# A change to a kernel

A Trainium2 kernel in Tile. Each change is traced through the code before it is run; then its result is given, and at the end why.

## The inputs

From the reference program:

~~~python
D_MODEL = 1024
BATCH = 1
SEQ = 1024
DEPTH = 1
CHUNK = 64
HEAD_DIM = 64
M_HEADS = 4
R_HEADS = 6
W_HEADS = 6
M_WIDTH = M_HEADS * HEAD_DIM
R_WIDTH = R_HEADS * HEAD_DIM
W_WIDTH = W_HEADS * HEAD_DIM
MIX_WIDTH = M_WIDTH + R_WIDTH + W_WIDTH
CONV_WIDTH = 4
W_LORA = 64
A_LORA = 64
G_LORA = 128
D_FF = -(-8 * D_MODEL // (3 * 256)) * 256
M_COLS = 4 * M_WIDTH + 2 * M_HEADS
R_COLS = 4 * R_WIDTH
W_COLS = 3 * W_WIDTH + W_LORA + A_LORA + G_LORA
P_COLS = M_COLS + R_COLS + W_COLS
RMS_EPS = 1e-6
HEAD_LN_EPS = 1e-5
RWKV_LN_EPS = 64e-5
ROPE_BASE = 10000.0
M_INIT = -1e30
kernel_name = "hybrid_mlstm_retention_rwkv7_trunk"
_first_inputs = setup_inputs
_narrow_inputs = setup_inputs
~~~

The reference program's inputs, by name, type and shape:

~~~text
x: float32 [1, 1024, 1024]
w_in: float32 [1, 1024, 3976]
ln1_g: float32 [1, 1024]
ln2_g: float32 [1, 1024]
lnf_g: float32 [1024]
m_conv: float32 [1, 4, 512]
m_b_i: float32 [1, 4]
m_b_f: float32 [1, 4]
m_ln_g: float32 [1, 256]
rw_mu: float32 [1, 1408]
rw_w0: float32 [1, 384]
rw_w_up: float32 [1, 64, 384]
rw_a0: float32 [1, 384]
rw_a_up: float32 [1, 64, 384]
rw_g_up: float32 [1, 128, 384]
rw_k_k: float32 [1, 384]
rw_k_a: float32 [1, 384]
rw_r_k: float32 [1, 384]
rw_ln_g: float32 [1, 384]
rw_ln_b: float32 [1, 384]
w_out: float32 [1, 1024, 1024]
w_gate: float32 [1, 1024, 2816]
w_up: float32 [1, 1024, 2816]
w_down: float32 [1, 2816, 1024]
~~~

## The kernel

This version passes the check below. Parts that the changes do not touch are left out, as marked.

~~~python
import math
from contextlib import ExitStack, nullcontext
from itertools import chain
import numpy as np
import concourse.bass as bass
import concourse.tile as tile
from concourse import mybir
from concourse._compat import with_exitstack
F32 = mybir.dt.float32
F32R = mybir.dt.float32r
AF = mybir.ActivationFunctionType
ALU = mybir.AluOpType
# ... lines 13 to 15 left out
P = 128
T = 1024
D = 1024
HF = 512
KT = 8
DH = 64
NC64 = 16
D_FF = 2816
FT = D_FF // P
# ... lines 25 to 45 left out
@with_exitstack
def trunk_kernel(ctx: ExitStack, tc: tile.TileContext, a: dict, out: bass.AP):
    nc = tc.nc
    V, S, G, PE, SY = nc.vector, nc.scalar, nc.gpsimd, nc.tensor, nc.sync
    const = ctx.enter_context(tc.tile_pool(name="const", bufs=1))
    act = ctx.enter_context(tc.tile_pool(name="act", bufs=4))
    dram = ctx.enter_context(tc.tile_pool(name="dram", bufs=1, space=DRAM))
    WRAW, WHL = 3, 4
    wp = ctx.enter_context(tc.tile_pool(name="wp", bufs=1))
    ev = ctx.enter_context(tc.tile_pool(name="ev", bufs=4))
    ps_a = ctx.enter_context(tc.tile_pool(name="ps_a", bufs=3, space=PSUM))
    ps_m = ctx.enter_context(tc.tile_pool(name="ps_m", bufs=3, space=PSUM))
    ps_c = ctx.enter_context(tc.tile_pool(name="ps_c", bufs=2, space=PSUM))
    def acc_tile():
        return ps_a.tile([P, HF], F32, name="acc", tag="acc")
    def misc_tile():
        return ps_m.tile([P, HF], F32, name="misc", tag="misc")
    def chain_tile():
        return ps_c.tile([P, HF], F32, name="chain", tag="chain")
    vec = const.tile([P, NVEC], F32, name="vec")
    SY.dma_start(out=vec, in_=a["vec"])
    def vc(name, i=0):
        lo = VEC[name][0] + i
        return vec[:, lo:lo + 1]
    def cc(name):
        lo, hi = CST[name]
        return cst[:, lo:hi]
    def split_hi(hi, src, scale=1.0):
# ... lines 74 to 84 stand in the diff
        split_hi(hi, raw)
        split_lo(lo, raw, hi, eng)
        return [(hi[:, j, :], lo[:, j, :]) for j in range(hi.shape[1])]
    def split_parts(parts, eng=None):
        return [w for p in parts for w in w_split(p, eng)]
    def load_w(src, eng=None):
        return split_parts([w_part(src[:, k:k + 4]) for k in (0, 4)], eng)
    def three(ps, w, xh, xl, ks=range(KT)):
        for k in ks:
            hi, lo = w[k]
            PE.matmul(ps, lhsT=hi, rhs=xh[:, k, :], start=(k == 0), stop=False)
            PE.matmul(ps, lhsT=hi, rhs=xl[:, k, :], start=False, stop=False)
            dense[0] = PE.matmul(ps, lhsT=lo, rhs=xh[:, k, :], start=False, stop=(k == KT - 1)).ins
    clock, events = [10.0], {}
# ... lines 99 to 104 stand in the diff
        live = [[0.0, None, g] for g in gens + sharing]
        holder = None
        while live:
            ready = [math.inf if (holder and s is not holder and s[2] in sharing) else
                     max(s[0], events.get(s[1], math.inf)) if s[1] else s[0] for s in live]
            clock[0] = max(clock[0], min(ready))
            s = next(s for s, r in zip(live, ready) if r <= clock[0])
            with nullcontext() if s[2] in sharing or dense[0] is None else tc.issue_after(dense[0]):
                got = next(s[2], None)
            if s is holder:
                holder = None
            if got is None:
                live.remove(s)
            elif isinstance(got, str):
                s[0], s[1] = clock[0], got
            else:
                clock[0] += got[0]
                s[0], s[1] = clock[0] + got[1], None
                if len(got) == 3:
                    holder = s
    QUARTERS = (range(0, 2), range(2, 4), range(4, 6), range(6, 8))
    PART, TOK = 6 * 0.23, 12 * 0.47e-3
    def rms_stats(pool, acc, ntt, tag, dst):
        ps = misc_tile()
        for t in range(ntt):
            for j, s in enumerate(acc):
                PE.matmul(ps[:, t:t + 1], lhsT=s[:, t * P:(t + 1) * P], rhs=ones1, start=(j == 0), stop=(j == len(acc) - 1))
        ms = pool.tile([P, KT], F32, name="ms", tag=f"ms{tag}")
# ... lines 133 to 138 left out
    two = (0, 1)
    ym_dram = [dram.tile([HF, 256], F32, name=f"ym_dram{h}", tag=f"ym_dram{h}") for h in two]
    yw_dram = [dram.tile([2, P, HF], F32, name=f"yw_dram{h}", tag=f"yw_dram{h}") for h in two]
    gate_dram = [dram.tile([6, P, HF], F32, name=f"gate_dram{h}", tag=f"gate_dram{h}") for h in two]
    add_dram = [dram.tile([3, P, HF], F32, name=f"add_dram{h}", tag=f"add_dram{h}") for h in two]
    mqk_dram = [dram.tile([4, P, HF], F32, name=f"mqk_dram{h}", tag=f"mqk_dram{h}") for h in two]
    v_dram = [dram.tile([HF, 2048], F32, name=f"v_dram{h}", tag=f"v_dram{h}") for h in two]
# ... lines 146 to 150 left out
    def rows_of(q):
        return slice(q * 64, (q + 1) * 64)
    big = ctx.enter_context(tc.tile_pool(name="big", bufs=2))
    ph1 = ctx.enter_context(ExitStack())
    sb = ph1.enter_context(tc.tile_pool(name="sb", bufs=1, reuse_waits="tile"))
    at = ph1.enter_context(tc.tile_pool(name="at", bufs=1, reuse_waits="tile"))
    NT = 9
    LAT, CHAIN, INV, ATT, NORM, MIX = (1.2, 1.6), 3.4, 28.0, 4.0, 4.0, 1.6
    def tmp(shape=None, name="t"):
        t = sb.tile([P, 520], F32, name=name, tag="t", bufs=NT)
        if shape is None:
            return t[:, 0:HF]
        n = int(np.prod(shape[1:]))
        v = t[:shape[0], 0:n]
        if len(shape) == 3:
            v = v.rearrange("p (a b) -> p a b", b=shape[2])
        return v
    def etmp(n=HF, name="e"):
        return ev.tile([P, 516], F32, name=name, tag="ev")[:, 0:n]
    xh, xl = zip(*([act.tile([P, KT, HF], F32R, name="act", tag="act") for _ in two] for _ in two))
    raw = [big.tile([P, KT, HF], F32, name="x_raw", tag="E") for _ in two]
    cst = const.tile([P, NCST], F32, name="cst")
    def load_x(h, k, n=2):
        SY.dma_start(out=raw[h][:, k:k + n], in_=a["xT"][:, k:k + n, h * HF:(h + 1) * HF])
# ... lines 175 to 183 left out
    SY.dma_start(out=cst, in_=a["cst"])
    first += [w_cm(2), [sb.tile([P, KT, P], F32, name="first_w", tag="kb")]]
    SY.dma_start(out=first[2][0], in_=a["w_cm"][5])
# ... lines 187 to 192 left out
    S.activation(ones1, neghalf[:, 0:1], AF.Copy, scale=-2.0)
# ... lines 194 to 199 left out
    hw0 = const.tile([P, 3], F32, name="hw0")
    V.tensor_scalar(hw0, vec[:, VEC["w0"][0]:VEC["w0"][1]], 0.5, None, ALU.mult)
    ha0 = const.tile([P, 3], F32, name="ha0")
    V.tensor_scalar(ha0, vec[:, VEC["a0"][0]:VEC["a0"][1]], 0.5, None, ALU.mult)
    up = sb.tile([P, 384], F32, name="up", tag="up")
    SY.dma_start(out=up, in_=a["wa_up"])
    sums = [[tmp(name="sqa") for _ in two] for _ in two]
    def split_x(h, k):
        xt, hi = raw[h][:, k, :], xh[h][:, k, :]
        S.activation(hi, xt, AF.Copy, scale=vc("ln1_g", k))
        V.scalar_tensor_tensor(xl[h][:, k, :], in0=xt, scalar=vc("ln1_g", k), in1=hi.bitcast(F32),
                               op0=ALU.mult, op1=ALU.subtract)
    def square_x(h, k):
        xt, acc = raw[h][:, k, :], sums[h][k % 2]
        sq = tmp(name="sq") if k > 1 else acc
# ... lines 215 to 229 left out
    def scale_x():
        h = len(scaled)
        scaled.append(h)
        rms_stats(sb, sums[h], 4, "a", rstd[:, 4 * h:4 * h + 4])
        ps = misc_tile()
        rms_expand(ps, rstd, 4 * h, 4)
        S.copy(out=RS[:, h * HF:(h + 1) * HF], in_=ps)
# ... lines 237 to 248 left out
    w_hi, w_lo = (sb.tile([P, KT, P], F32R, name="first_hl", tag="X", bufs=2) for _ in two)
# ... lines 250 to 252 left out
    def proj(*tiles, ws=None, between=iter(())):
        ws = ws or [load_w(a["w_cm"][idx], V) for idx, _ in tiles]
        for h in range(2):
            for (idx, done), w in zip(tiles, ws):
# ... lines 257 to 263 left out
                yield (PART, 0.0, True) if h == 0 or w is not ws[-1] else (PART, 0.0)
# ... lines 265 to 268 left out
    carries = sb.tile([P, 11], F32, name="carry", tag="carry")
    def shift_mix(idx, alloc_p, alloc_m, done):
        carry = carries[:, idx:idx + 1]
        def mix(h, ps):
# ... lines 273 to 281 left out
            S.activation(m, p[:, 1:HF + 1], AF.Copy, scale=omu[:, idx:idx + 1])
# ... lines 283 to 286 left out
    def take_wa(h, m):
        S.activation(m[0:64, :], m[0:64, :], AF.Tanh)
        wa.append(m)
    rkv = {}
    def rwkv_proj():
        rp = lambda: tmp((P, HF + 1), "rp")
        tiles = [shift_mix(0, rp, lambda: sb.tile([P, HF], F32, name="wa", tag="wa", bufs=2), take_wa)]
        for i in range(3):
            if i:
                yield f"taken{i - 1}"
            for n, j in (("r", 2), ("k", 5), ("v", 8)):
                def take(h, m, n=n, i=i):
                    rkv[n, i, h] = m
                    if n == "v":
                        signal(f"rkv{i}{h}", 1.5)
                tiles.append(shift_mix(j + i, rp, tmp, take))
            if i == 0:
                yield from proj(*tiles[:3], ws=first, between=x_steps())
                tiles = tiles[3:]
            for tile_ in tiles:
                yield from proj(tile_)
            tiles = []
    c3 = lambda z: z.rearrange("p (c t) -> p c t", t=64)
    hv, hv_E = {}, {}
    def rwkv_prep():
        for i in range(3):
            for h in range(2):
                yield f"rkv{i}{h}"
                if i:
                    yield f"chain{i - 1}{h}"
                yield from rwkv_half(i, h, *(rkv[n, i, h] for n in "rkv"))
    def rwkv_half(i, h, r, k, v):
        ch = slice(i * P, (i + 1) * P)
        pa = misc_tile()
        PE.matmul(pa, lhsT=up[64:128, ch], rhs=wa[h][64:128, :], start=True, stop=True)
        pw = misc_tile()
# ... lines 323 to 328 stand in the diff
        S.activation(t1, kk, AF.Square)
        pn = misc_tile()
        for t in range(4):
            PE.matmul(pn[:, 2 * t:2 * t + 2], lhsT=t1[:, t * P:(t + 1) * P], rhs=cc("ind"), start=True, stop=True)
        rn = sb.tile([P, 8], F32, name="rn", tag="rn")
        V.tensor_scalar(rn, pn[:, 0:8], 1e-24, None, ALU.max)
        G.tensor_tensor(rn, rn, neghalf[:, 0:8], ALU.pow)
        yield 2.6, 4.0
        S.activation(t1, th, AF.Identity, scale=hka[:, i:i + 1], bias=oka[:, i:i + 1])
        V.tensor_tensor(k, k, t1, ALU.mult)
        V.scalar_tensor_tensor(t1, in0=r, scalar=vc("r_k", i), in1=k, op0=ALU.mult, op1=ALU.mult)
        pb = misc_tile()
        PE.matmul(pb, lhsT=cc("bones"), rhs=t1, start=True, stop=True)
        V.tensor_tensor(t1, pb, v, ALU.mult)
        S.activation(t1, t1, AF.Identity, bias=vc("ln_b", i))
        SY.dma_start(out=add_dram[h][i], in_=t1)
        X = sb.tile([P, 8, 2, 64], F32, name="X", tag="X", bufs=2)
        pt = misc_tile()
        for t in range(4):
            PE.matmul(pt[:, t * P:(t + 1) * P], lhsT=v[:, t * P:(t + 1) * P], rhs=cc("center"), start=True, stop=True)
        p4 = pt.rearrange("p (t q d) -> p t q d", t=4, q=2)
        S.copy(out=X[64:128, 1::2, 0, :], in_=p4[64:128, :, 0, :])
# ... lines 351 to 358 stand in the diff
        er = tmp((P, 8, 65), "er")
        G.memset(er[:, :, 0:1], 1.0)
        S.activation(er[:, :, 1:65], c3(cs), AF.Exp, scale=-EDEC)
        ek = cs
        S.activation(ek, cs, AF.Exp, scale=EDEC)
        if h:
            signal(f"taken{i}", 3.0)
        yield 2.0, 6.0
        pe = misc_tile()
        for t in range(4):
            for q in range(2):
                PE.matmul(pe[rows_of(q), t * P:(t + 1) * P],
                          lhsT=rn[:, 2 * t + q:2 * t + q + 1].broadcast_to([P, 64]), rhs=ident,
                          start=True, stop=True)
        V.tensor_tensor(kk, kk, pe, ALU.mult)
        V.tensor_scalar(th, th, -0.5, -0.5, ALU.mult, ALU.add)
        V.tensor_tensor(th, th, kk, ALU.mult)
        E = big.tile([P, 8, 2, 256], F32, name="E", tag="E")
        kb = sb.tile([P, 8, 2, 64], F32, name="kb", tag="kb")
        for q in range(2):
            rows = rows_of(q)
            V.tensor_tensor(kb[rows, :, q, :], c3(th)[rows], c3(ek)[rows], ALU.mult)
            V.tensor_tensor(kb[rows, :, 1 - q, :], c3(k)[rows], c3(ek)[rows], ALU.mult)
            V.tensor_tensor(E[rows, :, q, 128:192], c3(kk)[rows], er[rows, :, 0:64], ALU.mult)
            G.tensor_tensor(E[rows, :, q, 192:256], c3(r)[rows], er[rows, :, 1:65], ALU.mult)
# ... lines 384 to 394 stand in the diff
                msk = cc("mask_k").unsqueeze(1).broadcast_to([P, 4, 64])
                V.tensor_tensor(E[orow, cs4, q, 192:256], g4[rows, :, 0:64], msk[rows], ALU.mult)
                V.tensor_tensor(E[orow, cs4, q, 128:192], g4[orow, :, 0:64], msk[orow], ALU.mult)
                V.tensor_tensor(E[:, cs4, q, 64:128], g4[:, :, 64:128],
                                cc("mask_r").unsqueeze(1).broadcast_to([P, 4, 64]), ALU.mult)
        dl = sb.tile([P, 8], F32, name="dl", tag="dl", bufs=3)
        G.tensor_copy(dl, er[:, :, 64])
        inv = rwkv_inverse_issue(i, h, E)
        hv_E[i, h] = E, inv
        signal(f"ab{i}{h}", 3.0)
        yield 2.2, 4.0
        V.tensor_tensor(kb, kb, er[:, :, 64:65].unsqueeze(3).broadcast_to([P, 8, 2, 64]), ALU.mult)
        for c0 in range(0, 8, 4):
            pt = misc_tile()
            for c in range(4):
                PE.transpose(out=pt[:, c * P:(c + 1) * P], in_=kb[:, c0 + c, :, :].rearrange("p a t -> p (a t)"),
                             identity=ident)
            S.copy(out=E[:, c0:c0 + 4, :, 0:64], in_=pt.rearrange("p (c q d) -> p c q d", c=4, q=2))
        hv[i, h] = dict(E=E, X=X, dl=dl)
        signal(f"prep{i}{h}", 1.0)
        yield 1.0, 1.0
    blk = lambda q, b: slice((1 - q) * 64 + b * 32, (1 - q) * 64 + b * 32 + 32)
    col = lambda b: slice(192 + b * 32, 224 + b * 32)
    lane = lambda g: slice(32 * g, 32 * g + 32)
    def rwkv_inverse_issue(i, h, E):
        ab_d = dram.tile([2, 2, 8, 32, 32], F32, name="ab_d", tag=f"ab_d{i}{h}")
        for q in range(2):
            for b in range(2):
                SY.dma_start(out=ab_d[b, q].rearrange("c s t -> s c t"), in_=E[blk(q, b), :, q, col(b)])
        return ab_d
    def rwkv_inverse():
        for i in range(3):
            for h in range(2):
                yield f"ab{i}{h}"
                E, ab_d = hv_E[i, h]
                MN = sb.tile([P, 32, 32], F32, name="MN", tag="MN")
                R = sb.tile([P, 8, 32], F32, name="R", tag="R")
                SY.dma_start(out=MN, in_=ab_d.rearrange("b q c s t -> (b q c) (s t)").unsqueeze(0).broadcast_to([4, 32, 1024]))
                SY.dma_start(out=R, in_=ab_d.rearrange("b q c (j g) t -> g (b q c) j t", g=4))
                yield 0.0, 11.0
                mf = MN.rearrange("p s t -> p (s t)")
                tv = ev.tile([P, 516], F32, name="rt", tag="ev")[:, 0:480].rearrange("p (s t) -> p s t", t=32)
                with late(V):
                    V.tensor_tensor(tv, mf[:, 34:34 + 15 * 66:66].unsqueeze(2).broadcast_to([P, 15, 32]), MN[:, 2:31:2], ALU.mult)
                V.tensor_tensor(MN[:, 1:30:2], MN[:, 1:30:2], tv, ALU.add)
                for u in range(1, 31, 2):
                    n, w = (u + 4) // 4, 31 - u
                    tv = sb.tile([P, 256], F32, name="rt", tag="tq", bufs=2)[:, 0:2 * n * w].rearrange("p (s j t) -> p s j t", j=2, t=w)
                    V.tensor_tensor(tv, R[:, 0:n, u:u + 2].unsqueeze(3).broadcast_to([P, n, 2, w]),
                                    MN[:, u:u + 2, u + 1:32].unsqueeze(1).broadcast_to([P, n, 2, w]), ALU.mult)
                    for j in range(2):
                        V.tensor_tensor(R[:, 0:n, u + 1:32], R[:, 0:n, u + 1:32], tv[:, :, j], ALU.add)
                yield 0.0, INV
                r_d = dram.tile([2, 2, 8, 32, 32], F32, name="r_d", tag=f"r_d{i}{h}")
                rf = R.rearrange("p s t -> p (s t)")
                for g in range(4):
                    G.memset(rf[lane(g), g::36], 1.0)
                SY.dma_start(out=r_d.rearrange("b q c (j g) t -> g (b q c) j t", g=4), in_=R)
                T11, Q = (sb.tile([P, 8, 32], F32, name="tq", tag="tq", bufs=2) for _ in two)
                for q in range(2):
                    for b in range(2):
                        SY.dma_start(out=E[blk(q, b), :, q, col(b)], in_=r_d[b, q].rearrange("c s t -> s c t"))
                yield 0.0, 9.0
# ... lines 458 to 463 stand in the diff
                    for q in range(2):
                        PE.matmul(q3[blk(q, 1), c, :], lhsT=E[blk(q, 0), c, q, col(1)], rhs=T11[blk(q, 0), c, :],
                                  start=True, stop=True)
                for q in range(2):
                    S.copy(out=Q[blk(q, 1)], in_=q3[blk(q, 1)])
                for c in range(8):
                    for q in range(2):
                        PE.matmul(r3[blk(q, 0), c, :], lhsT=Q[blk(q, 1), c, :], rhs=E[blk(q, 1), c, q, col(1)],
                                  start=True, stop=True)
                for q in range(2):
                    S.copy(out=E[blk(q, 0), :, q, col(1)], in_=r3[blk(q, 0)])
                signal(f"inv{i}{h}", 2.5)
                yield 1.7, 3.0
    def rwkv_chain():
        for i in range(3):
            yield from rwkv_chain_pair(i)
    def rwkv_chain_pair(i):
        st = None
        for h in range(2):
            yield f"inv{i}{h}"
            yield f"prep{i}{h}"
            E, X, dl = (hv[i, h][n] for n in ("E", "X", "dl"))
            for c in range(8):
                if c == 7 and h == 0:
                    yield f"prep{i}1"
                if c % 4 == 0:
                    if len(yws) > 1:
                        yield f"out{len(yws) - 2}"
                    yw = sb.tile([P, 4, 64], F32, name="yw", tag="yw", bufs=2)
                    var = sb.tile([P, 4], F32, name="yvar", tag="yvar", bufs=2)
                first, last = h == 0 and c == 0, h == 1 and c == 7
                if first:
                    st = sb.tile([P, 64], F32, name="st", tag="st", bufs=2)
                    G.memset(st, 0.0)
                    for q in range(2):
                        G.memset(X[rows_of(q), 0, q, :], 0.0)
                chn = chain_tile()
                pm = sb.tile([P, 64], F32, name="pm", tag="pm", bufs=2)
                for q in range(2):
                    PE.matmul(chn[rows_of(1 - q), 0:64], lhsT=E[:, c, q, 128:192], rhs=X[:, c, q, :],
# ... lines 504 to 506 left out
                for q in range(2):
                    PE.matmul(chn[rows_of(q), 64:128], lhsT=E[rows_of(1 - q), c, q, 192:256], rhs=pm[rows_of(1 - q), :],
                              start=False, stop=True, skip_group_check=True)
                for q in range(2):
                    d, o = rows_of(q), rows_of(1 - q)
                    PE.matmul(chn[o, 192:256], lhsT=E[d, c, q, 192:256], rhs=st[d, :], start=False, stop=False,
# ... lines 513 to 516 left out
                for q in range(2):
                    if not last:
                        PE.matmul(chn[rows_of(q), 128:192], lhsT=E[:, c, q, 0:64], rhs=X[:, c, q, :], start=False, stop=True,
                                  skip_group_check=True)
                for q in range(2):
                    PE.matmul(chn[rows_of(1 - q), 192:256], lhsT=E[:, c, q, 64:128], rhs=X[:, c, q, :], start=False, stop=True,
                              skip_group_check=True)
                if not last:
                    nX, n = (X, c + 1) if c < 7 else (hv[i, 1]["X"], 0)
                    nst = sb.tile([P, 64], F32, name="st", tag="st", bufs=2)
                    for q in range(2):
                        d = rows_of(q)
# ... lines 529 to 532 left out
                S.activation(sb.tile([P, 64], F32, name="ysq", tag="ysq"), chn[:, 192:256], AF.Square,
                             accum_out=var[:, c % 4:c % 4 + 1])
                if not last:
# ... lines 536 to 543 left out
    def rwkv_out():
        yield "gate"
        for i in range(3):
            for h in range(2):
                yield f"prep{i}{h}"
                for b in range(2):
                    n = 4 * i + 2 * h + b
                    sl = slice(b * 256, b * 256 + 256)
                    gate = lambda: sb.tile([P, 256], F32, name="gate", tag="gate", bufs=2)
# ... lines 553 to 562 left out
                    for c in range(4):
                        for q in range(2):
                            o = rows_of(1 - q)
                            PE.matmul(pt[rows_of(q), c * 64:(c + 1) * 64], lhsT=yw[o, c, :], rhs=ident[o, o], start=True, stop=True)
# ... lines 567 to 578 left out
    def rwkv_gate():
        gup = a_tile("gup")
        SY.dma_start(out=gup, in_=a["g_up"])
        def take(h, s):
            S.activation(s, s, AF.Tanh, scale=0.5)
            V.tensor_scalar(s, s, 0.5, 0.5, ALU.mult, ALU.add)
            for i in range(3):
                pg = misc_tile()
                PE.matmul(pg, lhsT=gup[:, i * P:(i + 1) * P], rhs=s, start=True, stop=True)
                for w in range(2):
                    g = etmp(name="g")
                    S.activation(g, pg, AF.Copy, scale=1.0 if w else vc("ln_g", i))
                    SY.dma_start(out=gate_dram[h][3 * w + i], in_=g)
        yield from proj(shift_mix(1, lambda: etmp(HF + 1, "gp"), lambda: etmp(name="sgl"), take))
        signal("gate", 5.0)
        yield 5.0, 0.0
    def mlstm_proj(j):
        carry = sb.tile([P, 3], F32, name="carry3", tag="carry3", bufs=2)
        def conv(h, ps):
# ... lines 598 to 606 left out
            S.activation(cv, p[:, 3:HF + 3], AF.Copy, scale=vc("conv", 4 * j + 3))
# ... lines 608 to 611 left out
            S.activation(th, cv, AF.Tanh, scale=0.5)
# ... lines 613 to 616 left out
    def tok_proj(g, ts=range(KT)):
        n = 264 if g == 0 else 256
        vh = {0: (0, 4), 5: (0, 4), 6: (0, 2)}.get(g)
        gc = {1: slice(0, 256), 6: slice(128, 256), 7: slice(0, 256)}.get(g)
        nv = vh[1] if vh else 0
        w = []
        for part in [w_part(a[f"w_tm{g}"][:, k:k + 2]) for k in range(0, KT, 2)]:
            if nv:
                heads = part[:, :, 0:64 * nv].rearrange("p k (h d) -> p k h d", d=64)
                mean = sb.tile([P, 2, nv], F32, name="wmean", tag="wmean", bufs=2)
# ... lines 627 to 630 left out
        for t in ts:
# ... lines 632 to 635 left out
                rot = at.tile([P, P], F32, name="rot", tag="rot", bufs=2)
                SY.dma_start(out=rot, in_=a["rot"][:, t, :])
            for k in range(KT):
                PE.matmul(o, lhsT=xh[h][:, k, sl], rhs=w[k][0], start=(k == 0), stop=False)
                PE.matmul(o, lhsT=xh[h][:, k, sl], rhs=w[k][1], start=False, stop=False)
                dense[0] = PE.matmul(o, lhsT=xl[h][:, k, sl], rhs=w[k][0], start=False, stop=(k == KT - 1)).ins
# ... lines 642 to 644 left out
            if g == 0:
                S.activation(vt, o[:, 0:256], AF.Copy, scale=rstd[:, t:t + 1])
                S.activation(GT[:, :, t, :], o[:, 256:264].rearrange("p (w h) -> p w h", h=4), AF.Copy, scale=rstd[:, t:t + 1])
            elif g in (2, 3, 4):
                v4, o4 = (z.rearrange("p (h x d) -> p h x d", x=2, d=32) for z in (vt, o))
                cs = rot.rearrange("p (w x d) -> p w x d", w=2, x=2)
# ... lines 651 to 654 left out
                for x in range(2):
                    V.scalar_tensor_tensor(b4[:, :, x, :], in0=o4[:, :, 1 - x, :], scalar=rstd[:, t:t + 1],
                                           in1=cs[:, 1, x:x + 1, :].broadcast_to([P, 4, 32]), op0=ALU.mult, op1=ALU.mult)
                G.tensor_tensor(v4, v4, b4, ALU.add)
            elif vh:
# ... lines 660 to 663 left out
            if gc:
                S.activation(vt[:, gc], o[:, gc], AF.Tanh, scale=rhalf[:, t:t + 1])
# ... lines 666 to 674 left out
        return at.tile([P, 384], F32, name=name, tag="a", bufs=11)[0:parts, 0:n]
    def mlstm_gates():
        lanes = [a_tile("gl", parts=32).rearrange("p (n t) -> p n t", n=3) for _ in two]
# ... lines 678 to 686 left out
        S.activation(t0, t0, AF.Ln, bias=1.0)
# ... lines 688 to 692 left out
        SY.dma_start(out=bl_d[0].unsqueeze(1), in_=t1[:, P - 1:P])
        SY.dma_start(out=bl_d[1].unsqueeze(1), in_=gf[:, P - 1:P])
# ... lines 695 to 702 left out
        SY.dma_start(out=mp_d.rearrange("(c h) -> h c", h=4), in_=mp[:, 0:8])
        mpl = at.tile([32, 1], F32, name="mpl", tag="mpl")
        SY.dma_start(out=mpl, in_=mp_d.unsqueeze(1))
# ... lines 706 to 710 left out
        SY.dma_start(out=g_d, in_=t1)
        V.tensor_tensor(gf, gf, t1, ALU.add)
        S.activation(gf, gf, AF.Exp, scale=-1.0)
        S.activation(gi, t1, AF.Exp, scale=-1.0, bias=mpl)
        S.activation(t0, gg, AF.Exp, bias=ng)
        V.tensor_scalar(t0, t0, 0.125, None, ALU.mult)
        dec = at.tile([32, 1], F32, name="dec", tag="dec")
        S.activation(dec, mpl, AF.Exp, bias=ng)
        d_d = dram.tile([32], F32, name="d_d", tag="d_d")
        SY.dma_start(out=d_d.unsqueeze(1), in_=dec)
        decr = at.tile([P, 8, 2], F32, name="decr", tag="decr")
        dfull = at.tile([P, 32], F32, name="dfull", tag="dfull")
        SY.dma_start(out=dfull, in_=d_d.unsqueeze(0).broadcast_to([P, 32]))
        dv = dfull.rearrange("r (c p q) -> r q c p", q=2, p=2)
        for q in range(2):
            S.copy(out=decr[rows_of(q)], in_=dv[rows_of(q), q])
        tok = at.tile([P, 4, 8, 4], F32, name="gtok", tag="gtok")
        pt = misc_tile()
        for w, z in enumerate((gg, gf, gi, t0)):
            PE.transpose(out=pt[:, w * 32:(w + 1) * 32], in_=z, identity=ident[0:32, 0:32])
        S.copy(out=tok, in_=pt[:, 0:P].rearrange("p (w c h) -> p w c h", w=4, c=8))
        mg.update(g_d=g_d, decr=decr, gs=tok[:, 0], emr=tok[:, 1], iw=tok[:, 2], sw=tok[:, 3])
    CS, RR = {}, {}
    def head_norm(y, n, eps, sq, gate):
        S.activation(sq, y, AF.Square)
        var = sb.tile([P, 8], F32, name="var", tag="var", bufs=2)[:, 0:n]
# ... lines 737 to 743 left out
    def chunk_of(c):
        return c // 4, slice((c % 4) * P, (c % 4) * P + P)
    def mlstm_load(c):
        h2, sl = chunk_of(c)
        qT, kT = (a_tile("mq", 256).rearrange("p (k t) -> p k t", k=2) for _ in two)
# ... lines 749 to 752 left out
        SY.dma_start(out=MV[:, :, 0:64], in_=v_dram[h2][sl, 0:256].rearrange("p (h d) -> p h d", d=64))
# ... lines 754 to 759 left out
    def mlstm_weights(c, ws):
        for q, w in enumerate(ws):
            G.tensor_tensor(w, w, cc("causal").unsqueeze(1).broadcast_to([P, 2, P]), ALU.add)
    def mlstm_exps(c, ws):
        for q, w in enumerate(ws):
            for p in range(2):
                hd = 2 * p + q
                S.activation(w[:, p, :], w[:, p, :], AF.Exp, scale=-1.0, bias=mg["gs"][:, c, hd:hd + 1])
    def mlstm_chunk(c, qT, kT, MV, ws):
        h2, sl = chunk_of(c)
        og = a_tile("og", 256)
        SY.dma_start(out=og, in_=v_dram[h2][sl, 256:512])
        hh = a_tile("hh", 260).rearrange("p (h d) -> p h d", h=4)
        scores = [misc_tile() for _ in two]
        for p in range(2):
            for q, pss in enumerate(scores):
                rows = rows_of(q)
                PE.matmul(pss[:, p * P:(p + 1) * P], lhsT=kT[rows, p, :], rhs=qT[rows, p, :], start=True, stop=True)
        for q, pss in enumerate(scores):
            rows = rows_of(q)
# ... lines 780 to 783 left out
            if c:
                for p in range(2):
                    PE.matmul(p4[:, 1, p, :], lhsT=qT[rows, p, :], rhs=CS["t"][rows, p, :], start=True, stop=True)
# ... lines 787 to 794 left out
        if c < KT - 1:
# ... lines 796 to 803 left out
            for p in range(2):
                for q in range(2):
                    PE.matmul(p3[rows_of(q), p, :], lhsT=ks[:, 2 * p + q, :], rhs=MV[:, 2 * p + q, :], start=True, stop=True)
# ... lines 807 to 824 left out
        SY.dma_start(out=ym_dram[h2][sl].rearrange("p (h d) -> p h d", d=64), in_=y)
    def ret_load(c):
        h2, sl = chunk_of(c)
        tiles = []
# ... lines 829 to 833 left out
    def ret_chunk(c, qt, kt, RV):
# ... lines 835 to 845 left out
        scores = [misc_tile() for _ in two]
        for p in range(3):
            for q, pss in enumerate(scores):
                rows = rows_of(q)
                PE.matmul(pss[:, p * P:(p + 1) * P], lhsT=kT[rows, p, :], rhs=qT[rows, p, :], start=True, stop=True)
        for q, pss in enumerate(scores):
            rows = rows_of(q)
# ... lines 853 to 857 left out
            if c:
                for p in range(3):
                    PE.matmul(p3[:, p, :], lhsT=qT[rows, p, :], rhs=RR["t"][rows, p, :], start=(p == 0), stop=False,
# ... lines 861 to 866 left out
        if c < KT - 1:
            pr = misc_tile()
            p3 = pr[:, 0:192].rearrange("p (a e) -> p a e", a=3)
            for p in range(3):
                for q in range(2):
                    hd = slice((2 * p + q) * 64, (2 * p + q) * 64 + 64)
                    PE.matmul(p3[rows_of(q), p, :], lhsT=kt[:, hd], rhs=RV[:, hd], start=True, stop=True)
# ... lines 874 to 884 left out
        SY.dma_start(out=rg, in_=v_dram[h2][sl, 1664:2048].rearrange("p (h d) -> p h d", d=64))
# ... lines 886 to 896 left out
    x2_dram = [dram.tile([KT, P, HF], F32, name=f"x2_dram{h}", tag=f"x2_dram{h}") for h in two]
    def norms():
        for h in range(2):
# ... lines 900 to 902 left out
            for t in range(0, 4, 2):
                ym = tmp((P, 2, 256), "ym")
                SY.dma_start(out=ym, in_=ym_dram[h][t * P:(t + 2) * P].rearrange("(t p) c -> p t c", p=P))
                yield 0.0, 4.0
                for k in range(2):
# ... lines 908 to 910 left out
                    sl = slice(t * P, (t + 2) * P)
                    S.activation(yh[:, k, sl], pt, AF.Copy, scale=vc("m_ln_g", k))
# ... lines 913 to 915 left out
            for i in range(2):
                yield f"out{4 * i + 2 * h + 1}"
                yw = tmp(name="ywt")
# ... lines 919 to 926 left out
    def out_tile(h, d, w, between=iter(()), after=None):
# ... lines 928 to 935 left out
        SY.dma_start(out=x2_dram[h][d], in_=r)
        def rest():
# ... lines 938 to 944 left out
            S.activation(x[:, d, :], r, AF.Copy, scale=vc("ln2_g", d))
        if after is None:
# ... lines 947 to 949 left out
    def load_residual(h):
        x2.append(big.tile([P, KT, HF], F32, name=f"x2_{h}", tag="E"))
        for d in range(KT):
            SY.dma_start(out=x2[h][:, d, :], in_=a["xT"][:, d, h * HF:(h + 1) * HF])
    def out_proj():
        yield "normed0"
        load_residual(0)
        for d in range(KT):
            w = load_w(a["w_out"][d])
            for n, _ in enumerate(out_tile(0, d, w)):
# ... lines 960 to 963 left out
    def second_norm(h, after=1):
# ... lines 965 to 972 left out
        S.copy(out=RS[:, h * HF:(h + 1) * HF], in_=pr)
    def fillers():
# ... lines 975 to 980 left out
        for n, got in enumerate(tok_proj(1)):
# ... lines 982 to 987 left out
        for h in range(2):
# ... lines 989 to 992 left out
            yT.append([act.tile([P, KT, HF], F32R, name="act", tag="act") for _ in two])
            signal(f"proj{h}", 5.0)
    def attention():
# ... lines 996 to 1005 left out
        for (name, cost, load, chunk, finish, store), start, ts in (
            (mlstm, "qkv_m", range(KT)), (ret, "qkv_r0", range(4)), (ret, "qkv_r1", range(4, KT)),
        ):
            yield start
            args, before = load(ts.start), None
            yield 0.0, 6.0
            weigh(ts.start, args)
            yield 0.0, 2.0
            exps(ts.start, args)
            for t in ts:
                y = chunk(t, *args)
                if t < ts.stop - 1:
                    args = load(t + 1)
                yield cost, ATT
                if t < ts.stop - 1:
                    weigh(t + 1, args)
                if store and before:
                    yield f"proj{t // 4}"
                    store(t - 1, *before)
                    yield 0.4, 0.0
                finish(t, *y)
                yield 0.0, NORM
                if t < ts.stop - 1:
                    exps(t + 1, args)
                before = y
                if t % 4 == 3:
                    if store:
                        yield 0.0, ATT
                        store(t, *y)
# ... lines 1035 to 1042 stand in the diff
        act2 = ph3.enter_context(tc.tile_pool(name="act2", bufs=3, reuse_waits="tile"))
        NPRE, AHEAD = 1, 3
        op = {}
        def act2_tile():
            return act2.tile([P, KT, HF], F32R, name="act2", tag="act2")
        def split(n, ks, src):
            hi, lo = op[n]
            split_hi(hi[:, ks, :], src)
            split_lo(lo[:, ks, :], src, hi[:, ks, :])
        def first_half():
            z0 = x2[0]
            for k in range(KT):
                split(1 + k // 4, k % 4, z0[:, k, :])
                if k % 2:
                    yield
        def second_half(d):
            z0, z1 = x2
            k = d % 4
            if d < 4:
                V.tensor_tensor(z0[:, k, :], z1[:, k, :], z0[:, k, :], ALU.subtract)
                split(5, k, z0[:, k, :])
                return
            G.tensor_tensor(z1[:, k, :], z1[:, d, :], z1[:, k, :], ALU.subtract)
            V.tensor_tensor(z0[:, k, :], z1[:, d, :], z0[:, k, :], ALU.subtract)
            split(3, k, z1[:, d, :])
            split(6, k, z0[:, k, :])
            G.tensor_tensor(z0[:, d, :], z0[:, k, :], z0[:, d, :], ALU.subtract)
        def product(ps, n, w, start, stop, between=iter(())):
# ... lines 1071 to 1082 left out
        a_dram = [dram.tile([P, FT, HF], F32, name=f"a_dram{h}", tag=f"a_dram{h}") for h in two]
        pre, direct = {}, {}
        DIRECT = range(FT - 4, FT)
        raws = (a["w_gate"], a["w_up"])
        state, silus = {}, []
        def wino(j, m):
            raw = {}
            def load():
                r = sb.tile([P, 4, HF], F32, name="rg", tag="rg", bufs=2)
                for i in two:
                    SY.dma_start(out=r[:, 2 * i:2 * i + 2, :], in_=raws[m][2 * j + i].rearrange("p (z k) c -> p z (k c)", z=2))
                raw.update({11: r[:, 0, :], 12: r[:, 1, :], 21: r[:, 2, :], 22: r[:, 3, :]})
            def split(z):
                return w_split(z.rearrange("p (k c) -> p k c", k=4))
            def sums():
                a11, a12, a21, a22 = (raw[z] for z in (11, 12, 21, 22))
                s1 = raw["s1"] = etmp(name="s1") if first == 1 else sb.tile([P, HF], F32, name="s1x", tag="s1x", bufs=2)
# ... lines 1100 to 1110 left out
            def prep(n):
                if n == first == 1:
                    load()
                a11, a12, a21, a22 = (raw[z] for z in (11, 12, 21, 22))
                if n == 5:
                    if first == 5:
                        return split(raw["s1"])
# ... lines 1118 to 1140 left out
            def mult(n, w):
                if n == order[0]:
                    if m == 0:
                        st["work"] = big.tile([P, KT, HF], F32, name="work", tag="E")
                    t = [st["work"][:, 4 * m + z, :] for z in range(4)]
                    st[m] = dict(zip(("s1", "s5", "v", "w"), t))
# ... lines 1147 to 1153 left out
                elif n == 5:
                    p["F"] = acc_tile()
                elif n in (6, 7, 4):
# ... lines 1157 to 1160 left out
                if n in (1, 5):
                    copy = S.copy(out=e[f"s{n}"], in_=ps)
                    with tc.issue_after(copy.ins):
# ... lines 1164 to 1166 left out
                elif n == 6:
# ... lines 1168 to 1172 left out
                elif n == 7:
# ... lines 1174 to 1182 left out
                elif n == 4:
# ... lines 1184 to 1188 left out
        GROUPS = (slice(0, 8), slice(8, 16), slice(16, FT))
        ah, fetched = {}, {}
        def fetch(h, f, n=4):
            r = fetched[h, f] = sb.tile([P, 4, HF], F32, name="rg", tag="rg", bufs=2)
            SY.dma_start(out=r[:, 0:n, :], in_=a_dram[h][:, f:f + n, :])
        def take(h, g, parts=None):
            gs = GROUPS[g]
            act_tile = lambda: act.tile([P, KT, HF], F32R, name="act", tag="act")
            if parts is None or parts.start == 0:
                ah[h, "t", g] = [new() for new in ((act_tile, act_tile), (act2_tile, act2_tile), (act2_tile, act_tile))[g]]
            hi, lo = ah[h, "t", g]
            for f in range(gs.start, gs.stop, 4)[parts or slice(None)]:
                here = [y for y in range(f, min(f + 4, gs.stop)) if h == 0 and y in DIRECT]
                n = min(4, gs.stop - f) - len(here)
                if n:
                    if (h, f) not in fetched:
                        fetch(h, f, n)
                    r = fetched.pop((h, f))
                parts = [(f + z, 2, r[:, z:z + 2, :]) for z in range(0, n, 2)] + [(y, 1, direct[y].unsqueeze(1)) for y in here]
                for y, m, src in parts:
                    o = slice(y - gs.start, y - gs.start + m)
                    split_hi(hi[:, o, :], src)
                    split_lo(lo[:, o, :], src, hi[:, o, :])
                    for z in range(m):
                        ah[h, y + z] = hi[:, o.start + z, :], lo[:, o.start + z, :]
        x3 = {}
        def final(h, sl, sqa):
            n = sl.stop - sl.start
            yield
            rs = sb.tile([P, 4], F32, name="rsc", tag="rsc", bufs=2)
            rms_stats(sb, sqa, n // P, "c", rs)
# ... lines 1220 to 1230 left out
        def down(h, d, sl):
            box = {}
            def mult(f0, w):
                if f0 == 0:
                    box["ps"] = chain_tile()
                    SY.dma_start(out=x3[h][:, d, sl], in_=x2_dram[h][d][:, sl])
                ps = box["ps"][:, 0:sl.stop - sl.start]
                for z, (hi, lo) in enumerate(w):
                    f = f0 + z
                    hi_a, lo_a = ah[h, f]
                    PE.matmul(ps, lhsT=hi, rhs=hi_a[:, sl], start=(f == 0), stop=False)
                    PE.matmul(ps, lhsT=hi, rhs=lo_a[:, sl], start=False, stop=False)
                    PE.matmul(ps, lhsT=lo, rhs=hi_a[:, sl], start=False, stop=(f == FT - 1))
                    if z % 2:
                        next(ends[0], None)
                if h == 0 and d == KT - 1 and f0 + 4 in (8, 16, 24):
                    take(1, f0 // 8)
                if f0 + 4 < FT:
                    return
                x = x3[h][:, d, sl]
                t = etmp(sl.stop - sl.start, "dn")
                V.tensor_tensor(t, ps, factor(h)[:, sl], ALU.mult)
                V.tensor_tensor(x, x, t, ALU.add)
                if d == 0:
                    sqa3[h] = sb.tile([P, HF], F32, name="sqa3", tag="pre", bufs=2 * NPRE)
                sqa = sqa3[h][:, sl]
                sq = etmp(sl.stop - sl.start, "sq3") if d else sqa
                S.activation(sq, x, AF.Square)
                if 0 < d < KT - 1:
                    V.tensor_tensor(sqa, sqa, sq, ALU.add)
                if d == KT - 1:
                    for _ in ends[0]:
# ... lines 1263 to 1269 stand in the diff
        hi0, lo0 = (act.tile([P, KT, HF], F32R, name="act", tag="act") for _ in two)
        t15, t15l, t6 = (act2_tile() for _ in range(3))
        op.update({1: (hi0[:, 0:4], lo0[:, 0:4]), 2: (hi0[:, 4:8], lo0[:, 4:8]), 5: (t15[:, 0:4], t15l[:, 0:4]),
                   3: (t15[:, 4:8], t15l[:, 4:8]), 6: (t6[:, 0:4], t6[:, 4:8])})
        w = load_w(a["w_out"][0])
        between = chain(second_norm(0, 4), first_half())
        held = []
        for d in range(KT):
            ahead = load_w(a["w_out"][d + 1]) if d < KT - 1 else None
            for _ in out_tile(1, d, w, between, held if d == KT - 1 else None):
                pass
            w = ahead
            if d in two:
                pairs[d][1]()
            if d == 2:
                second_half(0)
            if d > 1:
                second_half(d - 1)
        steps = second_norm(1, 4)
        t7, t4 = (act.tile([P, KT, HF], F32R, name="act", tag="act") for _ in two)
        op.update({7: (t7[:, 0:4], t7[:, 4:8]), 4: (t4[:, 0:4], t4[:, 4:8])})
        def last_operands():
            for z, n, k0 in ((x2[1], 7, 0), (x2[0], 4, 4)):
                for k in range(4):
                    split(n, k, z[:, k0 + k, :])
                    yield
        steps = chain(steps, last_operands())
        for j in range(NPRE):
            ws = [load_w(raw[2 * j]) for raw in raws]
            ps = []
            for m in two:
                ps.append(acc_tile())
                product(ps[m], 1, ws[m][0:4], True, True, steps)
                pre[j, m] = sb.tile([P, HF], F32, name="pre", tag="pre", bufs=2 * NPRE)
                copy = S.copy(out=pre[j, m], in_=ps[m])
                if j == m == 0:
                    with tc.issue_after(copy.ins):
                        held[0]()
                        second_half(KT - 1)
            g = etmp(name="g11")
            for m in two:
                product(ps[m], 2, ws[m][4:8], False, True, steps)
                if m == 0:
                    V.tensor_tensor(g, ps[m], factor(0), ALU.mult)
                    S.activation(g, g, AF.Silu)
                else:
                    V.tensor_tensor(g, g, ps[m], ALU.mult)
                    store(0, 2 * j, g)
        items = [item for pair, _ in pairs for item in pair]
        last = len(items)
        every = slice(0, HF)
        for h in two:
            for d in range(KT):
                parts = [every] if h == 0 or d < KT - 1 else [slice(0, 256), slice(256, HF)]
                for sl in parts:
                    items += down(h, d, sl)
        ready = []
        for i in range(len(items) + AHEAD):
            if i < len(items):
                ready.append(items[i][0]())
            i -= AHEAD
            if i < 0:
                continue
            items[i][1](ready[i])
# ... lines 1334 to 1343 stand in the diff
        for _ in ends[0]:
            pass
def _constants():
    f = np.float32
    c = np.zeros((P, NCST), f)
    def put(name, val):
        lo, hi = CST[name]
        c[:, lo:hi] = np.asarray(val, f).reshape(P, hi - lo)
    p = np.arange(P)
    put("ident", np.eye(P))
    put("bones", (p[:, None] // 64) == (p[None, :] // 64))
    put("ind", (p[:, None] // 64) == np.arange(2)[None, :])
    t = np.arange(64)
    put("mask_k", (p[:, None] % 64) < t[None, :])
    put("mask_r", (p[:, None] % 64) <= t[None, :])
    put("reset", np.broadcast_to((np.arange(128) % 64 != 0)[None, :], (P, P)))
    put("center", np.eye(P) - ((p[:, None] // 64) == (p[None, :] // 64)) / 64.0)
    put("causal", np.where(p[:, None] <= p[None, :], 0.0, 1e30))
    lg = np.log(1.0 - 2.0 ** (-5.0 - np.arange(6, dtype=np.float64)))
    put("qdec", np.exp((p[:, None] + 1.0) * lg[None, :]))
    put("kdec", np.exp(-(p[:, None] + 1.0) * lg[None, :]) * 0.125)
    put("cdec", np.exp(128.0 * lg)[2 * np.arange(3)[None, :] + p[:, None] // 64])
    theta = (1.0 / (f(10000.0) ** np.linspace(0.0, 1.0, 32, dtype=f))).astype(f)
    ang = np.arange(T, dtype=f)[:, None] * theta[None, :]
    cos, sin = np.cos(ang).astype(f), np.sin(ang).astype(f)
    rot = np.concatenate([cos, cos, -sin, sin], axis=1).reshape(KT, P, P).transpose(1, 0, 2)
    return c, np.ascontiguousarray(rot, f)
def _layout(inp):
    g = {k: np.asarray(v) for k, v in inp.items()}
# ... lines 1373 to 1389 left out
    for n in ("w_gate", "w_up"):
        ar[n] = np.ascontiguousarray(g[n][0].reshape(KT, P, FT, P).transpose(2, 1, 0, 3))
    ar["w_down"] = np.ascontiguousarray(g["w_down"][0].reshape(FT, P, KT, P).transpose(2, 1, 0, 3))
# ... lines 1393 to 1411 left out
def kernel(**inputs):
# ... lines 1413 to 1417 left out
    for name, v in ar.items():
# ... lines 1419 to 1425 left out
~~~

## The check

Each version is built for the chip and then run in the instruction-level simulator with its race detector on. The run must end, and the outputs must be finite and agree with the reference within bounds. A version can fail by a data race, a semaphore race, a deadlock, NaN or inf, wrong values, a read of memory that it has not written, or a refusal by the build. The simulator fills memory that was never written with NaN and refuses most reads of bytes that still belong to an earlier tile. Tile gives a tile its slot at its first write; tiles of one tag take their slots in the order in which the code first writes them, while other ready work may be reordered; a deadlock over slots is found when the kernel is built. The race detector takes semaphore waits and drains, with what follows from them, as order. Queue order serves between TensorE's matmuls and transposes, except in the row-tile case below; on another engine it does not order a compute instruction's write after an earlier compute instruction's read, whatever the distance. It also counts as data races, when nothing orders them, two engines on one PSUM bank and 32-partition quadrant, reads included; two matmuls from different row tiles of one tiling mode into one bank and quadrant; and two Pool instructions in which different Q7 cores both read or both write the same 16 partitions, the cores being counted from each operand's start partition. A wait on an engine's compute instruction covers its earlier compute instructions. Most reads of SBUF or PSUM bytes last written under another tensor's name are refused, padding included.

## Change 1, to the kernel above

~~~diff
--- before.py
+++ after.py
@@ -74,11 +74,12 @@
         S.activation(hi, src, AF.Copy, scale=scale)
     def split_lo(lo, src, hi, eng=None):
         (eng or V).tensor_tensor(lo, src, hi.bitcast(F32), ALU.subtract)
+    queue = [SY]
     def w_tile(k, n, name, dtype, bufs):
         return wp.tile([P, 528], dtype, name=name, tag=name, bufs=bufs)[:, 0:k * n].rearrange("p (k c) -> p k c", k=k)
     def w_part(src):
         raw = w_tile(*src.shape[1:], "wraw", F32, WRAW)
-        SY.dma_start(out=raw, in_=src)
+        queue[0].dma_start(out=raw, in_=src)
         return raw
     def w_split(raw, eng=None):
         hi, lo = (w_tile(*raw.shape[1:], n, F32R, WHL) for n in ("whi", "wlo"))
@@ -99,6 +100,12 @@
     def late(eng):
         return tc.issue_after(next(i for i in reversed(nc.cur_bb.bb.instructions) if i.engine == eng.engine))
     dense = [None]
+    def alternate(*rows):
+        prev = None
+        for pair in zip(*rows):
+            with nullcontext() if prev is None else tc.issue_after(prev):
+                for mm in pair:
+                    prev = mm().ins
     def signal(name, after=0.0):
         events[name] = clock[0] + after
     def weave(gens, sharing):
@@ -323,6 +330,8 @@
         PE.matmul(pw, lhsT=up[0:64, ch], rhs=wa[h][0:64, :], start=True, stop=True)
         th = tmp(name="th")
         S.activation(th, pa, AF.Tanh, scale=0.5, bias=ha0[:, i:i + 1])
+        cs = tmp(name="cs")
+        S.activation(cs, pw, AF.Tanh, scale=0.5, bias=hw0[:, i:i + 1])
         kk = tmp(name="kk")
         S.activation(kk, k, AF.Copy, scale=vc("k_k", i))
         t1 = tmp(name="t1")
@@ -351,8 +360,6 @@
         S.copy(out=X[0:64, 0::2, 1, :], in_=p4[0:64, :, 1, :])
         S.copy(out=X[64:128, 0::2, 0, :], in_=p4[0:64, :, 0, :])
         S.copy(out=X[0:64, 1::2, 1, :], in_=p4[64:128, :, 1, :])
-        cs = tmp(name="cs")
-        S.activation(cs, pw, AF.Tanh, scale=0.5, bias=hw0[:, i:i + 1])
         V.tensor_scalar(cs, cs, 0.5, 0.5, ALU.mult, ALU.add)
         for z in (slice(z, z + P) for z in range(0, HF, P)):
             V.tensor_tensor_scan(cs[:, z], data0=cc("reset"), data1=cs[:, z], initial=0.0, op0=ALU.mult, op1=ALU.add)
@@ -384,11 +391,9 @@
         yield 1.2, 7.0
         for c0 in range(0, 8, 4):
             grams = [misc_tile().rearrange("p (c x) -> p c x", c=4) for _ in two]
-            for c in range(4):
-                for q, g4 in enumerate(grams):
-                    rows = rows_of(q)
-                    PE.matmul(g4[:, c, :], lhsT=kb[rows, c0 + c, :, :].rearrange("p a t -> p (a t)"),
-                              rhs=E[rows, c0 + c, q, 128:256], start=True, stop=True)
+            gram = lambda q, c: PE.matmul(grams[q][:, c, :], lhsT=kb[rows_of(q), c0 + c, :, :].rearrange("p a t -> p (a t)"),
+                                          rhs=E[rows_of(q), c0 + c, q, 128:256], start=True, stop=True)
+            alternate(*([lambda q=q, c=c: gram(q, c) for c in range(4)] for q in two))
             for q, g4 in enumerate(grams):
                 rows, orow = rows_of(q), rows_of(1 - q)
                 cs4 = slice(c0, c0 + 4)
@@ -458,6 +463,7 @@
                 for q in range(2):
                     with late(V):
                         V.transpose(out=T11[blk(q, 0)], in_=E[blk(q, 0), :, q, col(0)])
+                yield 0.0, 1.5
                 pqr = misc_tile()
                 q3, r3 = (pqr[:, z:z + 256].rearrange("p (c t) -> p c t", c=8) for z in (0, 256))
                 for c in range(8):
@@ -1035,8 +1041,10 @@
                         yield 0.4, 0.0
                     before = None
                     signal(f"{name}{t // 4}", 3.0)
+    queue[0] = S
     weave([rwkv_chain(), rwkv_inverse(), rwkv_prep(), rwkv_out(), norms(), attention()],
           [rwkv_proj(), fillers(), out_proj()])
+    queue[0] = SY
     ph1.close()
     with ExitStack() as ph3:
         sb = ph3.enter_context(tc.tile_pool(name="sb3", bufs=1, reuse_waits="tile"))
@@ -1263,7 +1271,7 @@
                         pass
                     ends[0] = final(h, sl, [sqa, sq])
             return [(lambda f=f: w_split(w_part(a["w_down"][d][:, f:min(f + 4, FT)])), lambda w, f=f: mult(f, w))
-                    for f in range(0, FT, 4)]
+                    for f in ((0, 4, 8, 16, 12, 20) if (h, d) == (0, 0) else range(0, FT, 4))]
         ends = [iter(())]
         pairs = [wino(j, m) for j in range(FT // 2) for m in two]
         load_residual(1)
@@ -1334,10 +1342,9 @@
             ready[i] = None
             if i == last - 9:
                 fetch(0, 0)
-            if i in (last - 5, last - 4):
-                take(0, i - last + 5)
-            elif i in (last - 1, last + 1):
-                take(0, 2, slice((i - last + 1) // 2, (i - last + 1) // 2 + 1))
+            for n, (g, z) in {last - 5: (0, 0), last - 4: (1, 0), last - 1: (2, 0), last: (1, 1), last + 1: (2, 1)}.items():
+                if i == n:
+                    take(0, g, slice(z, z + 1) if g else None)
             if i == last - 1:
                 for h in two:
                     x3[h] = big.tile([P, KT, HF], F32, name="x3", tag="E")
~~~

### Trace

1. The hunks in order.
- `queue = [SY]`: `w_part` issues its weight DMA through `queue[0]` (tag `wraw`, 3 slots).
- `alternate`: a helper that adds issue edges between pairs of matmuls.
- `rwkv_half`: `cs = tmp(...)` and its Tanh move up, between `th` and `kk` (tag `t`, `NT = 9`; reads the misc bank `pw`).
- The old `cs` lines after the `X` copies go.
- The Gram matmuls go through `alternate` (two misc banks, `kb`, `E`).
- `rwkv_inverse`: `yield 0.0, 1.5` after the T11 transposes (tag `tq`).
- `weave`: `queue[0]` is `S` during it, `SY` after.
- `down`: block order 0, 4, 8, 16, 12, 20 for (0, 0).
- `take` calls: group 1 is split in two, at `last - 4` and `last`.

2. Queue. Inside `weave`, `w_part` becomes `S.dma_start` from DRAM to an SBUF F32 tile with no cast. The Trainium skill gives plain DMAs from ACT as HWDGE, so the operand is legal. The readers are the splits on S and V, and their semaphores come from the tile tracking of `raw`. In `load_w`, a DMA queued on ACT waits for a `wraw` slot whose last reader is an earlier split, so there the wait points backwards; in `tok_proj` four parts are loaded before the first split, so the fourth waits for a split later in the code and relies on that ready split being put first. The list is set back to `SY` before the third phase.

3. `alternate`. For c0=0 the rows are four lambdas for q=0 and four for q=1. `zip` yields (q0,c0), (q1,c0), then c=1, 2, 3, the same order as the old loops. Do the lambdas bind the right q and c? `lambda q=q, c=c` fixes them, and `gram` is called before `grams` or `c0` changes. Each q has its own misc tile and therefore its own bank, so row tile 0 (rows 0-63) and row tile 64 never share a bank. The edge from pair c to the last matmul of pair c-1 points backwards in the code, as does the outer edge to `dense[0]`. No cycle arises here, and `.ins` is an attribute the code already takes from `PE.matmul`.

4. Inverse yield. T11 and Q share tag `tq` with the `rt` tiles of the loop over `u`, all allocated by this one generator, in sequence. Q is first written after the yield, and no other generator writes `tq`. `pqr` comes after the yield, so no misc bank is held across it. This one is harmless.

5. Down order. For (0,0), `mult(0)` has `start` at f=0 and comes first. The last block is f0=20 with f=20 and 21, and `stop` is at f=21. For f0=16, `f0 + 4 < FT` is 20 < 22, so it returns; f0=12 returns; only 20 finishes. The weight slice uses the same f through `f=f`. The mid-group `take(1, ...)` needs `d == KT - 1`, so the order 16, 12 never meets it.

6. Are the operands present? Item `last` needs group 0, taken at `last-5`. Item `last+2` needs f 8-11, taken at `last-4`. Item `last+3` needs 16-19, taken at `last-1`. Item `last+4` needs 12-15, taken at `last`. Item `last+5` needs 20-21, taken at `last+1`. `take(0, 1, slice(1, 2))` finds `ah[0, "t", 1]` stored by the first part. All keys exist before use. The first writes of the `act` and `act2` tiles keep their order: group 0, 1, 2.

7. The `cs` move: data. `pw` is complete before the read, `hw0` is built before the weave, and the later `tensor_scalar` works on the same tile. `pw` is even freed sooner. Values are unchanged. What remains is slots.

8. Slots of tag `t`. `tmp` serves 9. Its users in this phase are `rp`, the mixed tiles `m` of r, k and v (`shift_mix(j + i, rp, tmp, take)`), and in `rwkv_half` `th`, `cs`, `kk`, `t1`, `er`. How many can be live when `t1` is first written?

9. i=0, h=0. `rkv00` fires 1.5 after v's first half is taken, while the second half still has matmuls to run. If the v1 mix is later in the code, r0 r1 k0 k1 v0 make 5; with `th`, `cs`, `kk`, `t1` that is 9. It fits. The following `rp` for v1 waits until `t1` is released by its store to `add_dram`, which needs no new `t` slot. Then v0 is released at the `center` matmuls, which gives room for `m`. After that r0, r1, k0, k1, v1, `th`, `kk`, `cs`, `er` make 9. This half gets through.

10. i=1, h=0. `rwkv_prep` waits on `rkv10` and then on `chain00`. The projection for i=1 waits only on `taken0`, signalled in `rwkv_half(0, 1)`. By the clock of `weave`, the chain of (0,0) needs `inv00`, which comes at least 11 + 28 + 9 after `ab00`, and then chunks at 3.4 or more each; with 8 chunks, at least 27 more. That is 80 or more after `ab00`. `taken0` comes about 20 to 25 after `ab00`. Six half-projections of 24 matmuls at 0.23 cost about 33, so they end near 60. `rwkv_proj` stands before `fillers` in the list, so it is chosen first. The exact place of the `chain` signal is in left-out lines, but it cannot precede the chain's start on `inv00`.

11. So at the start of `rwkv_half(1, 0, ...)` all six tiles r0 r1 k0 k1 v0 v1 of i=1 have already been written in code order. The h=1 three are read only in `rwkv_half(1, 1)`, later in the code. They hold 6 slots.

12. Before the change: `th` is 7, `kk` 8, `t1` 9. `cs` was allocated after `t1`'s store and v0's last read, so it found a free slot. The peak was exactly 9.

13. After the change: `th` 7, `cs` 8, `kk` 9, `t1` 10. `S.activation(t1, kk, AF.Square)` needs a tenth slot. Can any of the nine be released without `t1`? `kk` is read by that Square itself, and `th` by the Identity that writes `t1`. `cs` is needed by the scan and by `ek`, but its tile is also the operand of the `kb` products, which need `kk` scaled by `pe`, hence `rn`, hence `t1`. r0 and k0 enter `scalar_tensor_tensor(t1, ...)`, and v0 enters `tensor_tensor(t1, pb, v)`. r1, k1 and v1 wait for `rwkv_half(1, 1)`, whose `th` is a later first write of the same tag. None is released.

14. Could reordering help? First writes of one tag go in code order, and `t1` is next in that order, so no other schedule frees a slot. i=2 would meet the same count through `chain10`.

15. Weighing: the queue, the Gram matmuls, the inverse yield, the down order and the takes all close. The slot count is 10 against 9 at i=1, h=0, and every holder depends on the waiting write. The one soft point is the interleaving of the v1 mix against `chain00`, where the clock margin is around 20 or more. The forecast is a slot deadlock, found while the kernel is built.

Verdict before the run: it deadlocks (chance of passing: 12 in 100).

### Result

The version deadlocked.

~~~text
DeadlockException: Deadlock detected!
Tile t1_2396 (needed by I-2397, InstActivation from kernel.py::338) is waiting for a slot of tag 't' of pool 'sb' (bufs=9); all of that tag's slots are held by cs_2392, kk_2394, t_1296, t_1352, t_1396, t_1477, t_1543, t_1648, th_2390.
Tile gate_2431 (needed by I-2433, InstDMACopy from kernel.py::560) is waiting for a slot of tag 'gate' (without tag= or offset=, a tile's tag is its name) of pool 'sb' (bufs=2); all of that tag's slots are held by gate_1962, gate_1966.
Tile wraw_3361 (needed by I-3362, InstDMACopy from kernel.py::82) is waiting for a slot of tag 'wraw' (without tag= or offset=, a tile's tag is its name) of pool 'wp' (bufs=3); all of that tag's slots are held by wraw_3355, wraw_3357, wraw_3359.
Tile whi_3363 (needed by I-3365, InstActivation from kernel.py::74) is waiting for a slot of tag 'whi' (without tag= or offset=, a tile's tag is its name) of pool 'wp' (bufs=4); all of that tag's slots are held by whi_2760, whi_2764, whi_2768, whi_2772.
Tile rot_3162 (needed by I-3163, InstDMACopy from kernel.py::643) is waiting for a slot of tag 'rot' (without tag= or offset=, a tile's tag is its name) of pool 'at' (bufs=2); all of that tag's slots are held by rot_2941, rot_3071.
Tile yw_2908 (needed by I-3040, InstTensorCopy from kernel.py::538) is waiting for a slot of tag 'yw' (without tag= or offset=, a tile's tag is its name) of pool 'sb' (bufs=2); all of that tag's slots are held by yw_1873, yw_2357.
Tile acc_3223 (needed by I-3226, InstMatmult from kernel.py::645) is waiting for a slot of tag 'acc' (without tag= or offset=, a tile's tag is its name) of pool 'ps_a' (bufs=3); all of that tag's slots are held by acc_2940, acc_3070, acc_3161.
If the tiles on a line above must be live at the same time, raise bufs= for their tag or give some of them another tag.
  line 1429, in kernel: with tile.TileContext(nc) as tc:
~~~

## Trying a fix

Step 13 found it: `t1_2396` is the tenth tile of tag `t` against `bufs=9`; `th_2390`, `cs_2392`, `kk_2394` and the six `t_` mixes fill it. `cs` must follow the store of `t1`; `pw` moves along, so its bank is still held briefly.

~~~diff
--- before.py
+++ after.py
@@ -327,10 +327,6 @@
         pa = misc_tile()
         PE.matmul(pa, lhsT=up[64:128, ch], rhs=wa[h][64:128, :], start=True, stop=True)
-        pw = misc_tile()
-        PE.matmul(pw, lhsT=up[0:64, ch], rhs=wa[h][0:64, :], start=True, stop=True)
         th = tmp(name="th")
         S.activation(th, pa, AF.Tanh, scale=0.5, bias=ha0[:, i:i + 1])
-        cs = tmp(name="cs")
-        S.activation(cs, pw, AF.Tanh, scale=0.5, bias=hw0[:, i:i + 1])
         kk = tmp(name="kk")
         S.activation(kk, k, AF.Copy, scale=vc("k_k", i))
@@ -361,4 +357,8 @@
         S.copy(out=X[64:128, 0::2, 0, :], in_=p4[0:64, :, 0, :])
         S.copy(out=X[0:64, 1::2, 1, :], in_=p4[64:128, :, 1, :])
+        pw = misc_tile()
+        PE.matmul(pw, lhsT=up[0:64, ch], rhs=wa[h][0:64, :], start=True, stop=True)
+        cs = tmp(name="cs")
+        S.activation(cs, pw, AF.Tanh, scale=0.5, bias=hw0[:, i:i + 1])
         V.tensor_scalar(cs, cs, 0.5, 0.5, ALU.mult, ALU.add)
         for z in (slice(z, z + P) for z in range(0, HF, P)):
~~~

Six mixes with `th`, `kk`, `t1` make 9; `cs` and `er` then take the slots that `t1` leaves after its store and that `v` leaves. `pw` holds a misc bank across no yield, and `up` and `wa` stay live. No space is added. The remaining risk is a second fault in the queue on `S`, the issue edges of `alternate` or the new down order, which the build deadlock hid. Chance of passing: 84 in 100.

The patched version passed the check.

The pass confirms that the slot count closes for all three `i` and that the second fault the forecast feared does not show; it was not run on a chip. The patch cures the fault, but gives up the early `cs` Tanh and issues the `pw` matmul later. "`cs` must follow the store of `t1`" is stricter than the rule as an order of the code: in tag `t` with `NT = 9` it is enough that the first write of `cs` stands after that of `t1`. `cs` would then wait for the slot of `t1` or of `v`, and neither needs `cs` to be released. Calling the six `t_` tiles mixes rests on left-out lines.

## Why change 1 failed

The rule is in the check's account of Tile: a tile takes its slot at its first write, and tiles of one tag take them in code order. When every slot of a tag is held by a tile that can be released only through the waiting first write or a later one of that tag, none comes free.

The old place of `cs` protected these lines. It came after the store of `t1` and the last read of `v` in the `center` matmuls, so at its first write slots were coming free without any new tile of the tag. The other waits in the message are likely knock-on.

On a chip. The build stops while the instructions are being ordered, so no program exists and nothing reaches a chip.

The trace in hindsight. Step 13 decided it, and its count of ten against nine holds.

Step 8 is false in "Its users in this phase are": `norms` also draws `ym` and `ywt` from `tmp` in the same `weave`, and the first norm draws `sqa` and `sq` from the same tag. No tile of these names is among the holders, so the count stands.

Step 2 is incomplete in "The readers are the splits on S and V": `tok_proj` also forms `heads` from the `w_part` tile and allocates `mean` for it, and the lines that use them are left out. The deadlock does not turn on this.

Step 10's clock times are estimates and the `chain` signal lies in left-out lines. The message does not name the pair; i=1, h=0 is likely, since `yw` tiles already exist. Step 9's order for v1 was assumed; the failure likely came later than the first half, as it predicted. The i=2 case of step 14 was never reached in the failing version; the patched version builds through it.

To carry over. When a tile's first write is moved earlier among those of its tag, count the live tiles at each following first write, including any that another generator has already filled for later use. Then ask whether any holder can be released without the waiting write or a later first write of that tag.
